# A change to a kernel

A Trainium2 kernel in Tile. Each change is traced through the code before it is run; then its result is given, and at the end why.

## The inputs

From the reference program:

~~~python
D_MODEL = 2048
BATCH = 1
SEQ = 256
DEPTH = 2
HEAD_DIM = 64
RWKV_HEADS = 16
NSA_HEADS = 16
D_RWKV = RWKV_HEADS * HEAD_DIM
D_NSA = NSA_HEADS * HEAD_DIM
D_MIX = D_RWKV + D_NSA
DECAY_LORA = 96
AAA_LORA = 96
MV_LORA = 64
GATE_LORA = 256
GN_EPS = 64e-5
NSA_KV_HEADS = 4
NSA_KV = NSA_KV_HEADS * HEAD_DIM
CMP_BLOCK = 32
CMP_STRIDE = 16
CMP_HIDDEN = 256
SEL_BLOCK = 64
N_SELECT = 8
WINDOW = 512
Q_BLOCK = 128
ROPE_THETA = 10000.0
NEG = -1e30
FORCE = 1e4
D_FF = 4 * D_MODEL
LN_EPS = 1e-5
DN_ALPHA = (2 * DEPTH) ** 0.25
DN_BETA = (8 * DEPTH) ** -0.25
RWKV_COLS = 3 * D_RWKV + DECAY_LORA + AAA_LORA + GATE_LORA
NSA_COLS = D_NSA + 6 * NSA_KV + 3 * NSA_HEADS
IN_COLS = RWKV_COLS + NSA_COLS
kernel_name = "hymba_rwkv7_nsa_deepnorm_adaln"
_drawn_inputs = setup_inputs
def setup_inputs(seed: int = 0) -> dict:
    key = jax.random.key(seed)
    keys = iter(jax.random.split(key, 40))
    nrm = lambda shape, s: jax.random.normal(next(keys), shape, jnp.float32) * s
    unif = lambda shape, lo, hi: jax.random.uniform(next(keys), shape, jnp.float32, lo, hi)
    L, D = DEPTH, D_MODEL
    return {
        "x": nrm((BATCH, SEQ, D), 1.0),
        "c": nrm((BATCH, D), 1.0),
        "w_ada": nrm((L, D, 6 * D), 0.2 * D ** -0.5),
        "b_ada": nrm((L, 6 * D), 0.02),
        "w_in": nrm((L, D, IN_COLS), D ** -0.5),
        "rwkv_mu": unif((L, RWKV_COLS), 0.0, 1.0),
        "rwkv_w0": unif((L, D_RWKV), -6.5, -1.5),
        "rwkv_w2": nrm((L, DECAY_LORA, D_RWKV), 0.5 * DECAY_LORA ** -0.5),
        "rwkv_a0": nrm((L, D_RWKV), 0.1),
        "rwkv_a2": nrm((L, AAA_LORA, D_RWKV), 0.5 * AAA_LORA ** -0.5),
        "rwkv_g2": nrm((L, GATE_LORA, D_RWKV), GATE_LORA ** -0.5),
        "rwkv_k_k": 0.85 + nrm((L, D_RWKV), 0.05),
        "rwkv_k_a": 1.0 + nrm((L, D_RWKV), 0.05),
        "rwkv_r_k": nrm((L, RWKV_HEADS, HEAD_DIM), 0.1),
        "rwkv_lnx_g": 1.0 + nrm((L, D_RWKV), 0.05),
        "rwkv_lnx_b": nrm((L, D_RWKV), 0.02),
        "rwkv_v0": nrm((L - 1, D_RWKV), 0.1),
        "rwkv_v1": nrm((L - 1, D_RWKV, MV_LORA), D_RWKV ** -0.5),
        "rwkv_v2": nrm((L - 1, MV_LORA, D_RWKV), 0.5 * MV_LORA ** -0.5),
        "nsa_cmp_pos": nrm((L, 2, CMP_BLOCK, HEAD_DIM), 0.1),
        "nsa_cmp_w1": nrm((L, 2, CMP_BLOCK * HEAD_DIM, CMP_HIDDEN), (CMP_BLOCK * HEAD_DIM) ** -0.5),
        "nsa_cmp_w2": nrm((L, 2, CMP_HIDDEN, HEAD_DIM), CMP_HIDDEN ** -0.5),
        "w_out": nrm((L, D_MIX, D), DN_BETA * D_MIX ** -0.5),
        "ln1_g": 1.0 + nrm((L, D), 0.05),
        "ln1_b": nrm((L, D), 0.02),
        "mlp_w1": nrm((L, D, D_FF), D ** -0.5),
        "mlp_w2": nrm((L, D_FF, D), DN_BETA * D_FF ** -0.5),
        "ln2_g": 1.0 + nrm((L, D), 0.05),
        "ln2_b": nrm((L, D), 0.02),
    }
def setup_inputs(seed=0):
    import zlib
    import numpy as np
    out = dict(_drawn_inputs(seed))
    spreads = {}
    factors = {'rwkv_w2': 8.0,
     'rwkv_a0': 6.341,
     'rwkv_k_k': 6.233,
     'rwkv_k_a': 5.112,
     'rwkv_lnx_g': 5.844,
     'rwkv_lnx_b': 8.0,
     'rwkv_v0': 8.0,
     'nsa_cmp_pos': 5.565}
    for name, (base, spread) in spreads.items():
        noise = np.random.default_rng([zlib.crc32(name.encode()), seed]).standard_normal(out[name].shape)
        drawn = base * np.exp(spread * noise) if base else spread * noise
        out[name] = __import__('jax').numpy.asarray(drawn.astype(out[name].dtype))
    for name, factor in factors.items():
        out[name] = (out[name] * factor).astype(out[name].dtype)
    return out
~~~

## The kernel

This version passes the check below. Parts that the changes do not touch are left out, as marked.

~~~python
import math
from contextlib import ExitStack
import numpy as np
import concourse.bacc as bacc
import concourse.bass as bass
import concourse.tile as tile
from concourse import mybir
from concourse.bass_utils import run_bass_kernel_spmd
FT = mybir.dt.float32
FR = mybir.dt.float32r
I32 = mybir.dt.int32
AF = mybir.ActivationFunctionType
OP = mybir.AluOpType
PSUM = bass.MemoryType.PSUM
D, T, NL, FF = 2048, 256, 2, 8192
ALPHA = float((2 * NL) ** 0.25)
LN_EPS, GN_EPS = 1e-5, 64e-5
NEG = -1e30
NC_CMP = 15
LAM = -0.5 * math.exp(-0.5)
KORD = [0, 1, 2, 3, 8, 9, 10, 11, 12, 13, 14, 15, 4, 5, 6, 7]
PAIRS = [(4 * (2 * (j // 4)) + j % 4, 4 * (2 * (j // 4) + 1) + j % 4) for j in range(8)]
VOFF, _o = {}, 0
for _n, _w in (("bada", 96), ("mu", 28), ("w0", 8), ("a0", 8), ("kk", 8), ("ka", 8), ("rk", 8), ("lg", 8), ("lb", 8),
               ("v0", 8), ("l1g", 16), ("l1b", 16), ("l2g", 16), ("l2b", 16)):
    VOFF[_n] = (_o, _w)
    _o += _w
NV = _o
COFF, _o = {}, 0
for _n, _w in (("ident", 128), ("o1024", 1), ("bones", 128), ("cent", 128), ("rot", 128), ("cos", 256), ("sin", 256),
               ("rmask", 128), ("one", 1), ("amask", 256), ("cadd", 32), ("cmul", 32), ("hind", 2), ("hind64", 32),
               ("o2048", 1)):
    COFF[_n] = (_o, _w)
    _o += _w
NCST = _o
def constants():
    f = np.float32
    c = np.zeros((128, NCST), f)
    def put(n, v):
        o, w = COFF[n]
        c[:, o:o + w] = v
# ... lines 42 to 47 left out
    rot = np.zeros((128, 128), f)
# ... lines 49 to 55 left out
    put("cos", np.tile(np.cos(ang).T, (4, 1)))
    put("sin", np.tile(np.sin(ang).T, (4, 1)))
# ... lines 58 to 62 left out
    tt = p[:, None, None] + 128 * np.arange(2)[None, :, None]
    ok = (16 * np.arange(16)[None, None] + 31 <= tt) & (np.arange(16) < NC_CMP)[None, None]
    put("cadd", np.where(ok, f(0), f(NEG)).reshape(128, 32))
    put("cmul", ok.astype(f).reshape(128, 32))
    hi = (p[:, None] // 64 == np.arange(2)[None]).astype(f)
    put("hind", hi)
    put("hind64", np.einsum("xh,pq->xpqh", hi / f(64), np.eye(4, dtype=f)).reshape(128, 32))
    put("o2048", f(1.0 / 2048))
    return c
def lay_out(a):
    f = np.float32
# ... lines 74 to 82 left out
    RW, NB = 3520, 3520 + 1024
# ... lines 84 to 100 left out
    def normal(w):
        l, k, n = w.shape
        return w.reshape(l, k // 1024, 8, 128, n // 128, 128).transpose(0, 4, 1, 3, 2, 5).reshape(l, -1, 128, 1024)
    def kout(w, g):
        l, k, n = w.shape
        return w.reshape(l, k // (128 * g), g, 128, n).transpose(0, 1, 3, 2, 4).reshape(l, -1, 128, g * n)
# ... lines 107 to 109 left out
    rows = list(range(1024)) + [1024 + h * 64 + d for j in range(8) for h in PAIRS[j] for d in range(64)]
# ... lines 111 to 117 left out
    vec = np.zeros((NL, 128, NV), f)
    def put(n, v, l=slice(None)):
        o, wd = VOFF[n]
        vec[l, :, o:o + wd] = v
# ... lines 122 to 139 left out
    pos = a["nsa_cmp_pos"].reshape(NL, 2, 16, 2, 64).transpose(0, 4, 1, 3, 2).reshape(NL, 64, 64)
    out["pos"] = np.concatenate([pos, pos], 1)
    return {k: np.ascontiguousarray(v, dtype=f) for k, v in out.items()}
def tile_trunk(tc, ap, outT, dbg=None):
    nc = tc.nc
    V, A, G, PE, SY = nc.vector, nc.scalar, nc.gpsimd, nc.tensor, nc.sync
    with ExitStack() as ctx:
        sb = ctx.enter_context(tc.tile_pool(name="sb", bufs=1))
        psp = ctx.enter_context(tc.tile_pool(name="psp", bufs=1, space=PSUM))
        drp = ctx.enter_context(tc.tile_pool(name="drp", bufs=1, space=bass.MemoryType.DRAM))
        BUFS = {"S": 52, "OG": 4, "wf": 4, "wh": 2, "wl": 2, "UR": 8, "TM": 8, "BK": 8, "SV": 2, "QB": 2, "ZV": 2, "Us": 2, "rk": 4, "sh": 2,
                "loa": 1, "loc": 1, "sm": 2, "PT": 2, "pc": 2, "tya": 6, "tyc": 6, "tyn": 8,}
        def st(tag, shape, dt=FT, name=None):
            if dbg is not None:
                dbg.setdefault("_sz", {})
                dbg["_sz"][tag] = max(dbg["_sz"].get(tag, 0), int(np.prod(shape[1:])) * 4 * BUFS.get(tag, 1))
            return sb.tile(shape, dt, name=name or tag, tag=tag, bufs=BUFS.get(tag, 1))
        def slab(dt=FT, name="slab"):
            return st("S", [128, T], dt, name)
        def mx(th, shape, name="mx"):
            return psp.tile(shape, FT, name=name, tag="mx" + th, bufs=1 if th in "mn" else 2)
        def accb(shape, name="acc", tag="acc"):
            return psp.tile(shape, FT, name=name, tag=tag, bufs=2)
        def tiny(th, n, dt=FT):
            return st("ty" + th, [128, n], dt)
        cst = st("cst", [128, NCST])
        SY.dma_start(cst, ap["cst"])
        cs = lambda n: cst[:, COFF[n][0]:COFF[n][0] + COFF[n][1]]
        ident = cs("ident")
        Dt = st("Dt", [128, 32, 32])
        G.memset(Dt, 0.0)
        ax_d = drp.tile([128, 16, T], FT, name="ax_d")
        v_d = [drp.tile([128, 8, T], FT, name=f"v_d{l}") for l in range(NL)]
        def mm(o, l, r, start=True, stop=True):
            PE.matmul(o, l, r, start=start, stop=stop, skip_group_check=True)
        def dump(name, t):
            if dbg and name in dbg:
                SY.dma_start(dbg[name], t)
        def split(hi_src, lo_src=None):
            hi, lo = slab(FR, "hi"), slab(FR, "lo")
            A.copy(hi, hi_src)
            V.tensor_sub(lo, lo_src if lo_src is not None else hi_src, hi.bitcast(FT))
            return hi, lo
        def unit(src):
            wf = st("wf", [128, 1024])
            SY.dma_start(wf, src)
# ... lines 186 to 189 left out
            return wh, wl
        def mm3(o, w, x, first, last):
            (wh, wl), (xh, xl) = w, x
            mm(o, wh, xh, first, False)
            mm(o, wl, xh, False, False)
            mm(o, wh, xl, False, last)
        fill, done, count = [None], [0], [0]
        def block(src, u0, xs, evict, rot=False):
            bank = accb([128, 2, T])
            acc = bank[:, 0]
            for u in range(2):
                wh, wl = unit(src[u0 + u])
                for k in range(8):
                    s = slice(k * 128, k * 128 + 128)
                    mm3(acc, (wh[:, s], wl[:, s]), xs[u * 8 + k], u + k == 0, u * 8 + k == 15)
                if fill[0]:
                    fill[0](1)
                count[0] += 1
            with tc.high_priority(500000):
                evict(acc, bank[:, 1]) if rot else evict(acc)
        def kouter(src, u0, xs, evict, wide=False):
            accs = [accb([128, 2, T], tag=t) for t in ("acc", "acc", "mxc", "mxc", "mxa", "mxa")[:6 if wide else 4]]
            for kt in range(16):
                if wide and kt % 2 == 0:
                    wide(kt // 2)
                wh, wl = unit(src[u0 + kt])
                for b in range(8):
                    s = slice(b * 128, b * 128 + 128)
                    mm3(accs[b // 2][:, b % 2], (wh[:, s], wl[:, s]), xs(kt), kt == 0 and b % 2 == 0, kt == 15)
                if wide and kt % 2 == 1:
                    wh, wl = unit(src[u0 + 16 + kt // 2])
                    for k in (kt - 1, kt):
                        for b in range(4):
                            s = slice(k % 2 * 512 + b * 128, k % 2 * 512 + b * 128 + 128)
                            mm3(accs[4 + b // 2][:, b % 2], (wh[:, s], wl[:, s]), xs(k), k == 0 and b % 2 == 0, k == 15)
            with tc.high_priority(500000):
                for b in range(12 if wide else 8):
                    evict(b, accs[b // 2][:, b % 2])
        def rsqrt(y, v, t):
            V.tensor_scalar(y.bitcast(I32), v.bitcast(I32), -0.5, 1597463007.0, op0=OP.mult, op1=OP.add)
            for _ in range(3):
                V.tensor_mul(t, y, y)
                V.scalar_tensor_tensor(t, t, -0.5, v, op0=OP.mult, op1=OP.mult)
                V.scalar_tensor_tensor(y, t, 1.5, y, op0=OP.add, op1=OP.mult)
        def head_rsqrt(th, sq, ind, floor):
# ... lines 235 to 241 left out
            v, y, t = tiny(th, 4), tiny(th, 4), tiny(th, 4)
            V.tensor_scalar(v, tp.rearrange("p a b -> p (a b)"), floor, None, op0=OP.max)
            rsqrt(y, v, t)
            ex = st("ex" + th, [128, 4, 64])
            V.tensor_copy(ex, y[:, :, None].to_broadcast([128, 4, 64]))
            b = mx(th, [128, T], "rb")
            for i in range(2):
                mm(b[:, i * 128:i * 128 + 128], ex[:, 2 * i:2 * i + 2].rearrange("p a b -> p (a b)"), ident)
            return b
        vecs, mods = [], []
        for l in range(NL):
            v = st(f"vec{l}", [128, NV])
            SY.dma_start(v, ap["vec"][l])
            vecs.append(v)
            mods.append((st(f"mod{l}", [128, 96]), st(f"modh{l}", [128, 96])))
        def vc(l, n, i=None, w=1):
            o, wd = VOFF[n]
            return vecs[l][:, o:o + wd] if i is None else vecs[l][:, o + i:o + i + w]
        def cond_half(h):
            cb, th = st("SV", [128, 1024], name="cond"), st("QB", [128, 1024], name="condt")
            src = ap["c"]
            SY.dma_start(cb, bass.AP(tensor=src.tensor, offset=src.offset + h * 1024, ap=[[0, 128], [1, 1024]]))
            A.activation(th, cb, AF.Tanh, scale=0.5)
            V.scalar_tensor_tensor(cb, th, 1.0, cb, op0=OP.add, op1=OP.mult)
            return cb
# ... lines 267 to 273 left out
        MODG = {n: i * 16 for i, n in enumerate(("sh_m", "sc_m", "gt_m", "sh_f", "sc_f", "gt_f"))}
        def md(l, n, i=0, w=16):
            return mods[l][0][:, MODG[n] + i:MODG[n] + i + w]
        cT, cTt = st("cT", [128, 16]), tiny("n", 16)
        SY.dma_start(cT, ap["cT"])
        A.activation(cTt, cT, AF.Tanh, scale=0.5)
        V.scalar_tensor_tensor(cT, cTt, 1.0, cT, op0=OP.add, op1=OP.mult)
        V.tensor_scalar(cT, cT, 0.5, None, op0=OP.mult)
        one_sc = st("osc0", [128, 16])
        hs = []
        def ada_pe(src, u0, dst, bank, tag, n, gs):
            gv = bank([128, 512], "gv")
            for u in range(16 // n):
                w = st(tag, [128, n, 512], name="wap")
                part = src[u0 + u * n // 2].rearrange("p (a b) -> p a b", a=2)
                SY.dma_start(w, part if n == 2 else part[:, u % 2:u % 2 + 1])
                for k in range(n):
                    kt = u * n + k
                    r = slice(kt % 4 * 32, kt % 4 * 32 + 32)
                    mm(gv[r], cT[:, kt:kt + 1].to_broadcast([128, 32]), w[:, k], kt < 4, kt >= 12)
                yield
            w = 512 // len(gs)
            for i, g in enumerate(gs):
                gs[i] = st(g, [128, w], name="gs")
                A.copy(gs[i], gv[:, i * w:i * w + w])
            gt = gv.rearrange("p (a b) -> p a b", a=4)
            for i in range(4):
                PE.transpose(gt[:, i], gs[i * 128 // w][:, i * 128 % w:i * 128 % w + 128], ident)
            V.tensor_reduce(dst, gt[:, :, 0:128:32], axis=mybir.AxisListType.X, op=OP.add)
        def first(g):
            m4 = tiny("n", 4)
            for _ in ada_pe(ap["wad0"], 8 * g, m4, lambda *a: mx("nm"[g % 2], *a), "UR", 1, ["QN"]):
                pass
            ks = slice(2 * g, 2 * g + 2)
            V.tensor_add(md(0, "sh_m")[:, ks], m4[:, 0:2], vc(0, "bada", MODG["sh_m"] + 2 * g, 2))
            V.tensor_add(md(0, "sc_m")[:, ks], m4[:, 2:4], vc(0, "bada", MODG["sc_m"] + 2 * g, 2))
            V.tensor_scalar(one_sc[:, ks], md(0, "sc_m")[:, ks], 1.0, None, op0=OP.add)
            for kt in (2 * g, 2 * g + 1):
                x = st("BK", [128, T], name="xin")
                SY.dma_start(x, ap["xT"][:, kt])
                hi, lo, h = slab(FR, "hhi"), slab(FR, "hlo"), st("sh", [128, T + 1], name="h")
                A.activation(hi, x, AF.Identity, bias=md(0, "sh_m", kt, 1), scale=one_sc[:, kt:kt + 1])
                V.tensor_scalar(h[:, :T], x, one_sc[:, kt:kt + 1], md(0, "sh_m", kt, 1), op0=OP.mult, op1=OP.add)
                V.tensor_sub(lo, h[:, :T], hi.bitcast(FT))
                hs.append((hi, lo))
        for l in range(NL):
# ... lines 320 to 325 left out
            win = ap["win"][l]
            def shifted(acc, b, dst):
                t = st("sh", [128, T + 1], name="sht")
                G.memset(t[:, 0:1], 0.0)
                A.mul(t[:, 1:T + 1], acc, vc(l, "mu", b))
                V.scalar_tensor_tensor(dst, acc, omu[:, b:b + 1], t[:, 0:T], op0=OP.mult, op1=OP.add)
            lora, vT, rkt = {}, [None] * 8, {}
            def ev0(b, acc):
                t = st(f"lx{b}", [128, T]) if b < 4 else slab(name="vT") if b < 12 else st("rk", [128, T])
                shifted(acc, b, t)
# ... lines 336 to 487 left out
            def rwkv_c(H):
                SV = H["SV"]
# ... lines 490 to 494 left out
                for c in range(4):
# ... lines 496 to 505 left out
                    ZV = [st(f"ZV", [128, 4, 64]) for _ in range(2)]
# ... lines 507 to 533 left out
            def rwkv_out(H, half):
# ... lines 535 to 551 left out
                for p in range(4):
                    og, pi = H["og"][p], half * 4 + p
                    g2 = st("loc", [128, 256], name="g2")
                    SY.dma_start(g2, ap["g2"][l, pi])
                    ex = st("exc", [128, 2, 2, 64])
                    V.tensor_copy(ex, y.rearrange("p (a b) -> p a b", a=2)[:, :, 2 * p:2 * p + 2, None].to_broadcast([128, 2, 2, 64]))
                    rb = mx("c", [128, 2, T], "rb")
                    for i in range(2):
                        mm(rb[:, 0, i * 128:i * 128 + 128], ex[:, i].rearrange("p a b -> p (a b)"), ident)
                    mm(rb[:, 1], g2[:, 0:128], lora[2], True, False)
                    mm(rb[:, 1], g2[:, 128:256], lora[3], False, True)
                    V.tensor_mul(og, og, rb[:, 0])
                    V.tensor_scalar(og, og, vc(l, "lg", pi), vc(l, "lb", pi), op0=OP.mult, op1=OP.add)
                    V.tensor_add(og, og, H["bv"][p])
                    mix[pi] = H["bv"][p]
                    V.tensor_mul(mix[pi], og, rb[:, 1])
            def half_in(half):
                H = {"UR": [[None] * 2 for _ in range(4)], "TM": [[None] * 2 for _ in range(4)], "BK": [[None] * 2 for _ in range(4)],
# ... lines 570 to 578 left out
            def half_out(half, H):
                rwkv_b(H)
                rwkv_c(H)
                rwkv_out(H, half)
# ... lines 583 to 591 left out
            def extra(n):
                for _ in range(n):
                    next(ada_gen, None)
                    done[0] += 1
            fill[0] = extra if l == 0 else None
            half_out(0, half_in(0))
            def rope(acc, rp, dst):
                x = st("n1", [128, T], name="rx")
                A.copy(x, acc)
# ... lines 601 to 607 left out
            for kv in range(2):
                for gp in range(2):
                    t = slab(name="cin")
                    cin[kv][gp] = t
                    block(win, u, hs, lambda acc, rp, t=t: rope(acc, rp, t) if kv == 0 else A.copy(t, acc), True)
                    u += 2
            pos = st("pos", [128, 2, 2, 16])
            SY.dma_start(pos, ap["pos"][l].rearrange("p (a b c) -> p a b c", a=2, b=2))
            cw2 = st("cw2", [128, 2, 2, 64])
            SY.dma_start(cw2, ap["cw2"][l].rearrange("p (a b c) -> p a b c", a=2, b=2))
            kcd = st("kcd", [128, 2, 16])
            vcb = st("vcb", [64, 2, 128])
            G.memset(vcb, 0.0)
            def compress_in(kv):
                kcp = st("QN", [128, 16, 4, NC_CMP], name="kcp")
                for g in range(4):
                    rows = slice((g % 2) * 64, (g % 2) * 64 + 64)
                    for jj in range(2):
                        src = cin[kv][g // 2]
                        s = bass.AP(tensor=src.tensor, offset=src[rows, jj:jj + 1].offset, ap=[[src.ap[0][0], 64], [2, 16], [16, NC_CMP]])
                        V.tensor_add(kcp[jj * 64:jj * 64 + 64, :, g], s, pos[rows, kv, jj, :, None].to_broadcast([64, 16, NC_CMP]))
                return kcp
            def compress(kv, kcp):
                hid = mx("n", [128, 2, 64], "hid")
                for q in range(4):
                    w = st("wf", [128, 4, 256], name="cw1")
                    SY.dma_start(w, ap["cw1"][l, kv, q].rearrange("p (a b) -> p a b", a=4))
                    for j in range(4):
                        for b in range(2):
                            mm(hid[:, b, 0:60], w[:, j, b * 128:b * 128 + 128], kcp[:, 4 * q + j].rearrange("p g c -> p (g c)"),
                               q + j + b == 0, q * 4 + j == 15)
                x, y = st("cg1", [128, 2, 60]), st("cg2", [128, 2, 60])
                A.copy(x, hid[:, :, 0:60])
                A.activation(y, x, AF.Square)
                V.tensor_scalar(y, y, 0.044715, 1.0, op0=OP.mult, op1=OP.add)
                V.tensor_mul(y, y, x)
                A.activation(y, y, AF.Tanh, scale=math.sqrt(2.0 / math.pi))
                V.scalar_tensor_tensor(x, y, 1.0, x, op0=OP.add, op1=OP.mult)
                if kv == 0:
                    kp = mx("n", [128, 2, 16], "kp")
                    for g in range(4):
                        o = kp[(g % 2) * 64:(g % 2) * 64 + 64, g // 2, 0:NC_CMP]
                        for b in range(2):
                            mm(o, cw2[:, 0, b], x[:, b, g * NC_CMP:(g + 1) * NC_CMP], b == 0, b == 1)
                    A.mul(kcd[:, :, 0:NC_CMP], kp[:, :, 0:NC_CMP], 0.5)
                else:
                    vp = mx("n", [64, 2, 64], "vp2")
                    for g in range(4):
                        o = vp[(g % 2) * 32:(g % 2) * 32 + NC_CMP, g // 2]
                        for b in range(2):
                            mm(o, x[:, b, g * NC_CMP:(g + 1) * NC_CMP], cw2[:, 1, b], b == 0, b == 1)
                    for h in range(2):
                        A.mul(vcb[h * 32:h * 32 + NC_CMP, :, h * 64:h * 64 + 64], vp[h * 32:h * 32 + NC_CMP], 0.5)
            Kd = [[None] * 2 for _ in range(2)]
            kcp = compress_in(0)
            for br in range(2):
                for gp in range(2):
                    t = slab(name="Kd")
                    Kd[br][gp] = t
                    block(win, u, hs, lambda acc, rp, t=t: rope(acc, rp, t), True)
                    u += 2
# ... lines 669 to 688 left out
            for i in range(2):
                Vt.append([slab(name="Vt") for _ in range(2)])
                for a in range(2):
                    A.copy(Vt[i][a], va[i][:, a * T:a * T + T])
            def attend(j, q):
                gp = j // 4
                pc = st("pc", [128, 2, 2, 32])
                G.memset(pc, 0.0)
                for h in range(2):
                    rows = slice(h * 64, h * 64 + 64)
                    s = mx("n", [128, 2, 16], "cs")
                    for i in range(2):
                        mm(s[:, i, 0:NC_CMP], q[rows, i * 128:i * 128 + 128], kcd[rows, gp, 0:NC_CMP])
                    V.tensor_add(pc[:, :, h, 0:NC_CMP], s[:, :, 0:NC_CMP], cs("cadd").rearrange("p (a b) -> p a b", a=2)[:, :, 0:NC_CMP])
                pv = pc[:, :, :, 0:NC_CMP]
                m, sm = tiny("n", 4), tiny("n", 4)
                m4 = m.rearrange("p (a b) -> p a b", a=2)
                V.tensor_reduce(m4, pv, axis=mybir.AxisListType.X, op=OP.max)
                V.tensor_sub(pv, pv, m4[:, :, :, None].to_broadcast([128, 2, 2, NC_CMP]))
                A.activation(pv, pv, AF.Exp, scale=0.125)
                s4 = sm.rearrange("p (a b) -> p a b", a=2)
                V.tensor_reduce(s4, pv, axis=mybir.AxisListType.X, op=OP.add)
                V.reciprocal(sm, sm)
                gj = gates[:, :, j * 6:j * 6 + 6].rearrange("p a (h b) -> p a h b", b=3)
                V.tensor_mul(s4, s4, gj[:, :, :, 0])
                V.tensor_mul(pv, pv, s4[:, :, :, None].to_broadcast([128, 2, 2, NC_CMP]))
                cm = cs("cmul").rearrange("p (a b) -> p a b", a=2)[:, :, None, 0:NC_CMP].to_broadcast([128, 2, 2, NC_CMP])
                V.tensor_mul(pv, pv, cm)
                ct = mx("m", [64, T], "ct")
                for i in range(2):
                    PE.transpose(ct[:, i * 128:i * 128 + 128], pc[:, i].rearrange("p a b -> p (a b)"), ident)
                cts = st("a5", [64, T], name="cts")
                A.copy(cts, ct)
                o = mx("a", [128, T], "ot")
                mm(o, vcb[:, gp], cts, True, False)
                for br in range(2):
                    for h in range(2):
                        rows = slice(h * 64, h * 64 + 64)
                        s = mx("n", [128, 384], "sc")
                        mm(s[:, 0:128], q[rows, 0:128], Kd[br][gp][rows, 0:128])
                        mm(s[:, 128:384], q[rows, 128:256], Kd[br][gp][rows])
                        P = st("a9" if (j * 4 + br * 2 + h) % 3 == 2 else "sm", [128, 384], name="P")
                        m, z = tiny("n", 2), tiny("n", 2)
                        am = cs("amask")
                        V.tensor_tensor_reduce(P[:, 0:128], s[:, 0:128], am[:, 128:256], -0.125, 3e38, OP.add, OP.min, m[:, 0:1])
                        V.tensor_tensor_reduce(P[:, 128:384], s[:, 128:384], am, -0.125, 3e38, OP.add, OP.min, m[:, 1:2])
                        A.activation(P[:, 0:128], P[:, 0:128], AF.Exp, bias=m[:, 0:1], scale=-1.0, accum_out=z[:, 0:1])
                        A.activation(P[:, 128:384], P[:, 128:384], AF.Exp, bias=m[:, 1:2], scale=-1.0, accum_out=z[:, 1:2])
                        V.reciprocal(z, z)
                        V.tensor_mul(z, z, gj[:, :, h, 1 + br])
                        V.tensor_scalar(P[:, 0:128], P[:, 0:128], z[:, 0:1], None, op0=OP.mult)
                        V.tensor_scalar(P[:, 128:384], P[:, 128:384], z[:, 1:2], None, op0=OP.mult)
                        pt = mx("m", [128, 384], "pt")
                        for i in range(3):
                            PE.transpose(pt[:, i * 128:i * 128 + 128], P[:, i * 128:i * 128 + 128], ident)
                        pts = st("PT", [128, 384], name="pts")
                        (A.copy if h == 0 else V.tensor_copy)(pts, pt)
                        g = gp * 2 + h
                        mm(o[rows, 0:T], Vt[0][br][:, g * 64:g * 64 + 64], pts[:, 0:256], False, False)
                        mm(o[rows, 128:T], Vt[1][br][:, g * 64:g * 64 + 64], pts[:, 256:384], False, True)
                mix[8 + j] = q
                A.copy(q, o)
# ... lines 751 to 759 left out
            if dbg:
                for j in range(16):
                    if f"mixh{l}" in dbg:
                        SY.dma_start(dbg[f"mixh{l}"][:, j], mix[j][0].bitcast(FT))
                        SY.dma_start(dbg[f"mixl{l}"][:, j], mix[j][1].bitcast(FT))
            def norm_start():
                return {"t": [], "s0": None, "sd": None, "sq": None}
            def add_sq(N, d):
                x = st("a7", [128, T], name="d2")
                if N["sq"] is None:
                    N["sq"] = st("a3", [128, T], name="sq")
                    A.activation(N["sq"], d, AF.Square)
                else:
                    A.activation(x, d, AF.Square)
                    V.tensor_add(N["sq"], N["sq"], x)
            def norm_add(N, t):
                m = len(N["t"])
                N["t"].append(t)
                if m == 1:
                    N["s0"] = st("a1", [128, T], name="s0")
                    V.tensor_add(N["s0"], N["t"][0], t)
                elif 1 < m < 8:
                    V.tensor_add(N["s0"], N["s0"], t)
                if m == 7:
                    mp = mx("n", [128, T], "m0p")
                    mm(mp, cs("o1024").to_broadcast([128, 128]), N["s0"])
                    N["m0"] = st("a2", [128, T], name="m0")
                    A.copy(N["m0"], mp)
                    for x in N["t"]:
                        V.tensor_sub(x, x, N["m0"])
                        add_sq(N, x)
                elif m >= 8:
                    V.tensor_sub(t, t, N["m0"])
                    if N["sd"] is None:
                        N["sd"] = st("a5", [128, T], name="sd")
                        V.tensor_copy(N["sd"], t)
                    else:
                        V.tensor_add(N["sd"], N["sd"], t)
                    add_sq(N, t)
            def norm_end(N, emit):
                rows = mx("n", [1, 2, T], "lrow")
                mm(rows[:, 0], cs("o2048"), N["sd"])
                mm(rows[:, 1], cs("o2048"), N["sq"])
                rs = st("a9", [1, 2, T], name="lrow")
                A.copy(rs, rows)
                tp = mx("m", [128, 2, 2], "ltp")
                for a in range(2):
                    for i in range(2):
                        PE.transpose(tp[:, a, i:i + 1], rs[:, a, i * 128:i * 128 + 128], ident[0:1, 0:1])
                dm, v, t, ab = (tiny("n", n) for n in (2, 2, 2, 4))
                V.tensor_copy(dm, tp[:, 0])
                V.tensor_mul(t, dm, dm)
                V.tensor_sub(v, tp[:, 1], t)
                V.tensor_scalar(v, v, LN_EPS, None, op0=OP.add)
                rsqrt(ab[:, 0:2], v, t)
                V.tensor_mul(ab[:, 2:4], ab[:, 0:2], dm)
                AB = mx("n", [128, 2, 2, 128], "AB")
                for a in range(2):
                    for i in range(2):
                        mm(AB[:, a, i], ab[:, 2 * a + i:2 * a + i + 1].to_broadcast([128, 128]), ident)
                fl = lambda x: x.rearrange("p a b -> p (a b)")
                for m in range(16):
                    d = N["t"][m]
                    V.tensor_mul(d, d, fl(AB[:, 0]))
                    V.tensor_sub(d, d, fl(AB[:, 1]))
                    emit(m, d)
            def affine(n, g, b, sc, sh):
                dvv = st("aff", [128, 4, 16], name=n)
                o = tiny("n", 16)
                V.tensor_scalar(o, sc, 1.0, None, op0=OP.add)
                V.tensor_mul(dvv[:, 0], g, o)
                V.tensor_mul(dvv[:, 1], b, o)
                V.tensor_add(dvv[:, 1], dvv[:, 1], sh)
                V.tensor_scalar(dvv[:, 2], g, ALPHA, None, op0=OP.mult)
                V.tensor_scalar(dvv[:, 3], b, ALPHA, None, op0=OP.mult)
                return dvv
            def modulated(m, xn, dv4, hs):
                hi, lo, h = slab(FR, "hhi"), slab(FR, "hlo"), st("sh", [128, T + 1], name="h")
                A.activation(hi, xn, AF.Identity, bias=dv4[:, 1, m:m + 1], scale=dv4[:, 0, m:m + 1])
# ... lines 839 to 843 left out
            N = norm_start()
            res = [st("UR", [128, 2, T], name="res") for _ in range(8)]
            def ev_out(m, acc):
                x = st("BK", [128, T], name="axr")
                if l == 0:
                    SY.dma_start(x, ap["xT"][:, m])
                    A.mul(x, x, ALPHA)
                else:
                    SY.dma_start(x, ax_d[:, m])
                t = res[m // 2][:, m % 2]
                V.scalar_tensor_tensor(t, acc, og1[:, m:m + 1], x, op0=OP.mult, op1=OP.add)
                norm_add(N, t)
            wout = ap["wout"][l]
            if l > 0:
                kouter(wout, 0, lambda kt: mix[kt], ev_out)
            for m in range(8 if l > 0 else 0, 16):
                block(wout, 2 * m, mix, lambda acc: ev_out(m, acc))
            dv4 = affine("aff1", vc(l, "l1g"), vc(l, "l1b"), md(l, "sc_f"), md(l, "sh_f"))
            hs = []
            def emit1(m, xn):
                modulated(m, xn, dv4, hs)
                A.activation(xn, xn, AF.Identity, bias=dv4[:, 3, m:m + 1], scale=dv4[:, 2, m:m + 1])
            norm_end(N, emit1)
            if dbg and f"h{l}" in dbg:
                for m in range(16):
                    SY.dma_start(dbg[f"h{l}"][:, m], hs[m][0].bitcast(FT))
            ada_todo = []
            cc = [cond_half(0), cond_half(1)]
            ada_todo = [(0, b) for b in range(80, 96)] + [(1, b) for b in range(80)] if l == 0 else [(1, b) for b in range(80, 96)]
            def some_ada(n):
                for _ in range(n):
                    if ada_todo:
                        al, b = ada_todo.pop(0)
                        for h in range(2):
                            ada(al, b, h, cc[h])
            y = [st("TM", [128, 2, T], name="y") for _ in range(8)]
            og2 = st("og2", [128, 16])
            N = norm_start()
            w1, w2 = ap["w1"][l], ap["w2"][l]
            for g in range(4):
                hid = [None] * 16
                def ev_hid(b, acc):
                    t = st("sh", [128, T + 1], name="relu2")
                    A.activation(t[:, :T], acc, AF.Relu)
# ... lines 888 to 899 left out
                for m in range(16):
                    yt = y[m // 2][:, m % 2]
                    def ev_y(acc):
                        if g == 0:
                            A.copy(yt, acc)
                        elif g < 3:
                            V.tensor_add(yt, yt, acc)
                        else:
                            V.tensor_add(yt, yt, acc)
                            if m == 0:
                                V.tensor_scalar(og2, md(l, "gt_f"), 1.0, None, op0=OP.add)
                            t = res[m // 2][:, m % 2]
                            V.scalar_tensor_tensor(t, yt, og2[:, m:m + 1], t, op0=OP.mult, op1=OP.add)
                            norm_add(N, t)
                    block(w2, g * 32 + 2 * m, hid, ev_y)
                    some_ada(1)
            some_ada(200)
            if l == 0:
                dv4 = affine("aff2", vc(l, "l2g"), vc(l, "l2b"), md(1, "sc_m"), md(1, "sh_m"))
                hs = []
                def emit2(m, xn):
                    modulated(m, xn, dv4, hs)
                    A.activation(xn, xn, AF.Identity, bias=dv4[:, 3, m:m + 1], scale=dv4[:, 2, m:m + 1])
                    SY.dma_start(ax_d[:, m], xn)
                norm_end(N, emit2)
            else:
                def emit3(m, xn):
                    V.tensor_scalar(xn, xn, vc(l, "l2g", m), vc(l, "l2b", m), op0=OP.mult, op1=OP.add)
                    SY.dma_start(outT[:, m], xn)
                norm_end(N, emit3)
def kernel(**inputs):
    arrays = lay_out(inputs)
    nc = bacc.Bacc("TRN2", target_bir_lowering=False, num_devices=1)
    aps = {n: nc.dram_tensor("in_" + n, a.shape, FT, kind="ExternalInput").ap() for n, a in arrays.items()}
    outT = nc.dram_tensor("outT", (128, 16, T), FT, kind="ExternalOutput").ap()
    with tile.TileContext(nc) as tc:
        tile_trunk(tc, aps, outT)
    r = run_bass_kernel_spmd(nc, [{"in_" + n: a for n, a in arrays.items()}], core_ids=[0])
    o = np.asarray(r.results[0]["outT"])
    return np.ascontiguousarray(o.transpose(1, 0, 2).reshape(D, T).T)[None]
~~~

## The check

Each version is built for the chip and then run in the instruction-level simulator with its race detector on. The run must end, and the outputs must be finite and agree with the reference within bounds. A version can fail by a data race, a semaphore race, a deadlock, NaN or inf, wrong values, a read of memory that it has not written, or a refusal by the build. The simulator fills memory that was never written with NaN and refuses most reads of bytes that still belong to an earlier tile. Tile gives a tile its slot at its first write; tiles of one tag take their slots in the order in which the code first writes them, while other ready work may be reordered; a deadlock over slots is found when the kernel is built.

## Change 1, to the kernel above

~~~diff
--- before.py
+++ after.py
@@ -29,7 +29,7 @@
 COFF, _o = {}, 0
 for _n, _w in (("ident", 128), ("o1024", 1), ("bones", 128), ("cent", 128), ("rot", 128), ("cos", 256), ("sin", 256),
                ("rmask", 128), ("one", 1), ("amask", 256), ("cadd", 32), ("cmul", 32), ("hind", 2), ("hind64", 32),
-               ("o2048", 1)):
+               ("o2048", 1), ("hm", 2)):
     COFF[_n] = (_o, _w)
     _o += _w
 NCST = _o
@@ -67,6 +67,7 @@
     hi = (p[:, None] // 64 == np.arange(2)[None]).astype(f)
     put("hind", hi)
     put("hind64", np.einsum("xh,pq->xpqh", hi / f(64), np.eye(4, dtype=f)).reshape(128, 32))
+    put("hm", (p[:, None] // 16 == np.arange(2)[None]).astype(f) / f(2))
     put("o2048", f(1.0 / 2048))
     return c
 def lay_out(a):
@@ -194,7 +195,7 @@
             mm(o, wl, xh, False, False)
             mm(o, wh, xl, False, last)
         fill, done, count = [None], [0], [0]
-        def block(src, u0, xs, evict, rot=False):
+        def block(src, u0, xs, evict, rot=False, prio=500000):
             bank = accb([128, 2, T])
             acc = bank[:, 0]
             for u in range(2):
@@ -205,7 +206,7 @@
                 if fill[0]:
                     fill[0](1)
                 count[0] += 1
-            with tc.high_priority(500000):
+            with tc.high_priority(prio):
                 evict(acc, bank[:, 1]) if rot else evict(acc)
         def kouter(src, u0, xs, evict, wide=False):
             accs = [accb([128, 2, T], tag=t) for t in ("acc", "acc", "mxc", "mxc", "mxa", "mxa")[:6 if wide else 4]]
@@ -246,7 +247,7 @@
             V.tensor_copy(ex, y[:, :, None].to_broadcast([128, 4, 64]))
             b = mx(th, [128, T], "rb")
             for i in range(2):
-                mm(b[:, i * 128:i * 128 + 128], ex[:, 2 * i:2 * i + 2].rearrange("p a b -> p (a b)"), ident)
+                PE.transpose(b[:, i * 128:i * 128 + 128], ex[:, 2 * i:2 * i + 2].rearrange("p a b -> p (a b)"), ident)
             return b
         vecs, mods = [], []
         for l in range(NL):
@@ -302,8 +303,9 @@
             V.tensor_reduce(dst, gt[:, :, 0:128:32], axis=mybir.AxisListType.X, op=OP.add)
         def first(g):
             m4 = tiny("n", 4)
-            for _ in ada_pe(ap["wad0"], 8 * g, m4, lambda *a: mx("nm"[g % 2], *a), "UR", 1, ["QN"]):
-                pass
+            with tc.high_priority(500000):
+                for _ in ada_pe(ap["wad0"], 8 * g, m4, lambda *a: mx("nm"[g % 2], *a), "UR", 1, ["QN"]):
+                    pass
             ks = slice(2 * g, 2 * g + 2)
             V.tensor_add(md(0, "sh_m")[:, ks], m4[:, 0:2], vc(0, "bada", MODG["sh_m"] + 2 * g, 2))
             V.tensor_add(md(0, "sc_m")[:, ks], m4[:, 2:4], vc(0, "bada", MODG["sc_m"] + 2 * g, 2))
@@ -557,7 +559,7 @@
                     V.tensor_copy(ex, y.rearrange("p (a b) -> p a b", a=2)[:, :, 2 * p:2 * p + 2, None].to_broadcast([128, 2, 2, 64]))
                     rb = mx("c", [128, 2, T], "rb")
                     for i in range(2):
-                        mm(rb[:, 0, i * 128:i * 128 + 128], ex[:, i].rearrange("p a b -> p (a b)"), ident)
+                        PE.transpose(rb[:, 0, i * 128:i * 128 + 128], ex[:, i].rearrange("p a b -> p (a b)"), ident)
                     mm(rb[:, 1], g2[:, 0:128], lora[2], True, False)
                     mm(rb[:, 1], g2[:, 128:256], lora[3], False, True)
                     V.tensor_mul(og, og, rb[:, 0])
@@ -615,49 +617,55 @@
             SY.dma_start(pos, ap["pos"][l].rearrange("p (a b c) -> p a b c", a=2, b=2))
             cw2 = st("cw2", [128, 2, 2, 64])
             SY.dma_start(cw2, ap["cw2"][l].rearrange("p (a b c) -> p a b c", a=2, b=2))
-            kcd = st("kcd", [128, 2, 16])
-            vcb = st("vcb", [64, 2, 128])
-            G.memset(vcb, 0.0)
+            kcd = st("kcd", [128, 2, 2, 16])
+            G.memset(kcd, 0.0)
+            vcb = st("vcb", [32, 2, 128])
             def compress_in(kv):
-                kcp = st("QN", [128, 16, 4, NC_CMP], name="kcp")
+                kcp = st("QN", [128, 16, 4, 16], name="kcp")
+                G.memset(kcp[:, :, :, NC_CMP:16], 0.0)
                 for g in range(4):
                     rows = slice((g % 2) * 64, (g % 2) * 64 + 64)
                     for jj in range(2):
                         src = cin[kv][g // 2]
                         s = bass.AP(tensor=src.tensor, offset=src[rows, jj:jj + 1].offset, ap=[[src.ap[0][0], 64], [2, 16], [16, NC_CMP]])
-                        V.tensor_add(kcp[jj * 64:jj * 64 + 64, :, g], s, pos[rows, kv, jj, :, None].to_broadcast([64, 16, NC_CMP]))
+                        V.tensor_add(kcp[jj * 64:jj * 64 + 64, :, g, 0:NC_CMP], s, pos[rows, kv, jj, :, None].to_broadcast([64, 16, NC_CMP]))
                 return kcp
             def compress(kv, kcp):
-                hid = mx("n", [128, 2, 64], "hid")
+                hid = mx("n", [128, 256], "hid")
                 for q in range(4):
                     w = st("wf", [128, 4, 256], name="cw1")
                     SY.dma_start(w, ap["cw1"][l, kv, q].rearrange("p (a b) -> p a b", a=4))
                     for j in range(4):
-                        for b in range(2):
-                            mm(hid[:, b, 0:60], w[:, j, b * 128:b * 128 + 128], kcp[:, 4 * q + j].rearrange("p g c -> p (g c)"),
-                               q + j + b == 0, q * 4 + j == 15)
-                x, y = st("cg1", [128, 2, 60]), st("cg2", [128, 2, 60])
-                A.copy(x, hid[:, :, 0:60])
-                A.activation(y, x, AF.Square)
+                        o = j % 2 * 64
+                        mm(hid[o:o + 64], kcp[:, 4 * q + j].rearrange("p g c -> p (g c)"), w[:, j], q * 4 + j < 2, q * 4 + j > 13)
+                xr, y = slab(name="xr"), slab(name="gy")
+                xr, y = xr[0:64], y[0:64]
+                A.copy(xr, hid[64:128])
+                V.tensor_add(xr, xr, hid[0:64])
+                A.activation(y, xr, AF.Square)
                 V.tensor_scalar(y, y, 0.044715, 1.0, op0=OP.mult, op1=OP.add)
-                V.tensor_mul(y, y, x)
+                V.tensor_mul(y, y, xr)
                 A.activation(y, y, AF.Tanh, scale=math.sqrt(2.0 / math.pi))
-                V.scalar_tensor_tensor(x, y, 1.0, x, op0=OP.add, op1=OP.mult)
+                V.scalar_tensor_tensor(xr, y, 1.0, xr, op0=OP.add, op1=OP.mult)
+                xt = mx("n", [128, 2, 64], "xt")
+                for b in range(2):
+                    PE.transpose(xt[:, b], xr[:, b * 128:b * 128 + 128], ident[0:64, 0:64])
+                x = st("cg1", [128, 2, 64])
+                A.copy(x, xt)
                 if kv == 0:
                     kp = mx("n", [128, 2, 16], "kp")
                     for g in range(4):
-                        o = kp[(g % 2) * 64:(g % 2) * 64 + 64, g // 2, 0:NC_CMP]
                         for b in range(2):
-                            mm(o, cw2[:, 0, b], x[:, b, g * NC_CMP:(g + 1) * NC_CMP], b == 0, b == 1)
-                    A.mul(kcd[:, :, 0:NC_CMP], kp[:, :, 0:NC_CMP], 0.5)
+                            mm(kp[g % 2 * 64:g % 2 * 64 + 64, g // 2], cw2[:, 0, b], x[:, b, g * 16:g * 16 + 16], b == 0, b == 1)
+                    for h in range(2):
+                        A.mul(kcd[h * 64:h * 64 + 64, :, h], kp[h * 64:h * 64 + 64], 0.5)
                 else:
-                    vp = mx("n", [64, 2, 64], "vp2")
-                    for g in range(4):
-                        o = vp[(g % 2) * 32:(g % 2) * 32 + NC_CMP, g // 2]
+                    vp = mx("n", [32, 2, 64], "vp2")
+                    for gp in range(2):
                         for b in range(2):
-                            mm(o, x[:, b, g * NC_CMP:(g + 1) * NC_CMP], cw2[:, 1, b], b == 0, b == 1)
+                            mm(vp[:, gp], x[:, b, gp * 32:gp * 32 + 32], cw2[:, 1, b], b == 0, b == 1)
                     for h in range(2):
-                        A.mul(vcb[h * 32:h * 32 + NC_CMP, :, h * 64:h * 64 + 64], vp[h * 32:h * 32 + NC_CMP], 0.5)
+                        A.activation(vcb[:, :, h * 64:h * 64 + 64], vp, AF.Copy, scale=cs("hm")[0:32, h:h + 1])
             Kd = [[None] * 2 for _ in range(2)]
             kcp = compress_in(0)
             for br in range(2):
@@ -692,32 +700,29 @@
                     A.copy(Vt[i][a], va[i][:, a * T:a * T + T])
             def attend(j, q):
                 gp = j // 4
-                pc = st("pc", [128, 2, 2, 32])
-                G.memset(pc, 0.0)
-                for h in range(2):
-                    rows = slice(h * 64, h * 64 + 64)
-                    s = mx("n", [128, 2, 16], "cs")
-                    for i in range(2):
-                        mm(s[:, i, 0:NC_CMP], q[rows, i * 128:i * 128 + 128], kcd[rows, gp, 0:NC_CMP])
-                    V.tensor_add(pc[:, :, h, 0:NC_CMP], s[:, :, 0:NC_CMP], cs("cadd").rearrange("p (a b) -> p a b", a=2)[:, :, 0:NC_CMP])
-                pv = pc[:, :, :, 0:NC_CMP]
+                pc = st("pc", [128, 2, 2, 16])
+                s = mx("n", [128, 2, 2, 16], "cs")
+                for i in range(2):
+                    mm(s[:, i].rearrange("p a b -> p (a b)"), q[:, i * 128:i * 128 + 128], kcd[:, gp].rearrange("p a b -> p (a b)"))
+                mask = lambda n: cs(n).rearrange("p (a b) -> p a b", a=2)[:, :, None, :].to_broadcast([128, 2, 2, 16])
+                V.tensor_add(pc, s, mask("cadd"))
+                pv = pc
                 m, sm = tiny("n", 4), tiny("n", 4)
                 m4 = m.rearrange("p (a b) -> p a b", a=2)
                 V.tensor_reduce(m4, pv, axis=mybir.AxisListType.X, op=OP.max)
-                V.tensor_sub(pv, pv, m4[:, :, :, None].to_broadcast([128, 2, 2, NC_CMP]))
+                V.tensor_sub(pv, pv, m4[:, :, :, None].to_broadcast([128, 2, 2, 16]))
                 A.activation(pv, pv, AF.Exp, scale=0.125)
                 s4 = sm.rearrange("p (a b) -> p a b", a=2)
                 V.tensor_reduce(s4, pv, axis=mybir.AxisListType.X, op=OP.add)
                 V.reciprocal(sm, sm)
                 gj = gates[:, :, j * 6:j * 6 + 6].rearrange("p a (h b) -> p a h b", b=3)
                 V.tensor_mul(s4, s4, gj[:, :, :, 0])
-                V.tensor_mul(pv, pv, s4[:, :, :, None].to_broadcast([128, 2, 2, NC_CMP]))
-                cm = cs("cmul").rearrange("p (a b) -> p a b", a=2)[:, :, None, 0:NC_CMP].to_broadcast([128, 2, 2, NC_CMP])
-                V.tensor_mul(pv, pv, cm)
-                ct = mx("m", [64, T], "ct")
+                V.tensor_mul(pv, pv, s4[:, :, :, None].to_broadcast([128, 2, 2, 16]))
+                V.tensor_mul(pv, pv, mask("cmul"))
+                ct = mx("m", [32, T], "ct")
                 for i in range(2):
                     PE.transpose(ct[:, i * 128:i * 128 + 128], pc[:, i].rearrange("p a b -> p (a b)"), ident)
-                cts = st("a5", [64, T], name="cts")
+                cts = st("a5", [32, T], name="cts")
                 A.copy(cts, ct)
                 o = mx("a", [128, T], "ot")
                 mm(o, vcb[:, gp], cts, True, False)
@@ -765,11 +770,11 @@
             def norm_start():
                 return {"t": [], "s0": None, "sd": None, "sq": None}
             def add_sq(N, d):
-                x = st("a7", [128, T], name="d2")
                 if N["sq"] is None:
                     N["sq"] = st("a3", [128, T], name="sq")
                     A.activation(N["sq"], d, AF.Square)
                 else:
+                    x = st("a7", [128, T], name="d2")
                     A.activation(x, d, AF.Square)
                     V.tensor_add(N["sq"], N["sq"], x)
             def norm_add(N, t):
@@ -790,38 +795,53 @@
                         add_sq(N, x)
                 elif m >= 8:
                     V.tensor_sub(t, t, N["m0"])
-                    if N["sd"] is None:
+                    if m == 8:
                         N["sd"] = st("a5", [128, T], name="sd")
                         V.tensor_copy(N["sd"], t)
-                    else:
+                    elif m < 15:
                         V.tensor_add(N["sd"], N["sd"], t)
-                    add_sq(N, t)
-            def norm_end(N, emit):
-                rows = mx("n", [1, 2, T], "lrow")
-                mm(rows[:, 0], cs("o2048"), N["sd"])
-                mm(rows[:, 1], cs("o2048"), N["sq"])
-                rs = st("a9", [1, 2, T], name="lrow")
-                A.copy(rs, rows)
-                tp = mx("m", [128, 2, 2], "ltp")
-                for a in range(2):
-                    for i in range(2):
-                        PE.transpose(tp[:, a, i:i + 1], rs[:, a, i * 128:i * 128 + 128], ident[0:1, 0:1])
-                dm, v, t, ab = (tiny("n", n) for n in (2, 2, 2, 4))
-                V.tensor_copy(dm, tp[:, 0])
-                V.tensor_mul(t, dm, dm)
-                V.tensor_sub(v, tp[:, 1], t)
-                V.tensor_scalar(v, v, LN_EPS, None, op0=OP.add)
-                rsqrt(ab[:, 0:2], v, t)
-                V.tensor_mul(ab[:, 2:4], ab[:, 0:2], dm)
-                AB = mx("n", [128, 2, 2, 128], "AB")
-                for a in range(2):
-                    for i in range(2):
-                        mm(AB[:, a, i], ab[:, 2 * a + i:2 * a + i + 1].to_broadcast([128, 128]), ident)
+                    if m < 15:
+                        add_sq(N, t)
+                if m == 14:
+                    rows = N["rows"] = mx("n", [1, 2, T], "lrow")
+                    mm(rows[:, 0], cs("o2048"), N["sd"], True, False)
+                    mm(rows[:, 1], cs("o2048"), N["sq"], False, False)
+            def norm_end(N, emit, last=False):
+                with tc.high_priority(3000000):
+                    rows = N["rows"]
+                    sq = st("a7", [128, T], name="d2")
+                    A.activation(sq, N["t"][15], AF.Square)
+                    mm(rows[:, 0], cs("o2048"), N["t"][15], False, True)
+                    mm(rows[:, 1], cs("o2048"), sq, False, True)
+                    rs = st("a9", [1, 2, T], name="lrow")
+                    A.copy(rs, rows)
+                    tp = mx("m", [128, 2, 2], "ltp")
+                    for a in range(2):
+                        for i in range(2):
+                            PE.transpose(tp[:, a, i:i + 1], rs[:, a, i * 128:i * 128 + 128], ident[0:1, 0:1])
+                    dm, v, t, ab = (tiny("n", n) for n in (2, 2, 2, 4))
+                    A.activation(t, tp[:, 0], AF.Square)
+                    V.tensor_copy(dm, tp[:, 0])
+                    V.scalar_tensor_tensor(v, tp[:, 1], LN_EPS, t, op0=OP.add, op1=OP.subtract)
+                    rsqrt(ab[:, 0:2], v, t)
+                    V.tensor_mul(ab[:, 2:4], ab[:, 0:2], dm)
+                    AB = mx("n", [128, 2, 2, 128], "AB")
+                    for a in range(2):
+                        for i in range(2):
+                            PE.transpose(AB[:, a, i], ab[:, 2 * a + i:2 * a + i + 1].to_broadcast([128, 128]), ident)
                 fl = lambda x: x.rearrange("p a b -> p (a b)")
+                A_, B_ = fl(AB[:, 0]), fl(AB[:, 1])
+                if last:
+                    cp = st("SV", [128, 2, T], name="ABs")
+                    A.copy(cp.rearrange("p a b -> p (a b)"), AB.rearrange("p a i b -> p (a i b)"))
                 for m in range(16):
                     d = N["t"][m]
-                    V.tensor_mul(d, d, fl(AB[:, 0]))
-                    V.tensor_sub(d, d, fl(AB[:, 1]))
+                    if last and m % 4 == 3:
+                        G.tensor_mul(d, d, cp[:, 0])
+                        G.tensor_sub(d, d, cp[:, 1])
+                    else:
+                        V.tensor_mul(d, d, A_)
+                        V.tensor_sub(d, d, B_)
                     emit(m, d)
             def affine(n, g, b, sc, sh):
                 dvv = st("aff", [128, 4, 16], name=n)
@@ -857,7 +877,7 @@
             if l > 0:
                 kouter(wout, 0, lambda kt: mix[kt], ev_out)
             for m in range(8 if l > 0 else 0, 16):
-                block(wout, 2 * m, mix, lambda acc: ev_out(m, acc))
+                block(wout, 2 * m, mix, lambda acc: ev_out(m, acc), prio=3000000 if m == 15 else 500000)
             dv4 = affine("aff1", vc(l, "l1g"), vc(l, "l1b"), md(l, "sc_f"), md(l, "sh_f"))
             hs = []
             def emit1(m, xn):
@@ -870,8 +890,11 @@
             ada_todo = []
             cc = [cond_half(0), cond_half(1)]
             ada_todo = [(0, b) for b in range(80, 96)] + [(1, b) for b in range(80)] if l == 0 else [(1, b) for b in range(80, 96)]
+            quota = [0.0, len(ada_todo) / 118]
             def some_ada(n):
-                for _ in range(n):
+                quota[0] += n * quota[1]
+                while quota[0] >= 1:
+                    quota[0] -= 1
                     if ada_todo:
                         al, b = ada_todo.pop(0)
                         for h in range(2):
@@ -911,9 +934,9 @@
                             t = res[m // 2][:, m % 2]
                             V.scalar_tensor_tensor(t, yt, og2[:, m:m + 1], t, op0=OP.mult, op1=OP.add)
                             norm_add(N, t)
-                    block(w2, g * 32 + 2 * m, hid, ev_y)
+                    block(w2, g * 32 + 2 * m, hid, ev_y, prio=3000000 if g * 16 + m == 63 else 500000)
                     some_ada(1)
-            some_ada(200)
+            some_ada(1000)
             if l == 0:
                 dv4 = affine("aff2", vc(l, "l2g"), vc(l, "l2b"), md(1, "sc_m"), md(1, "sh_m"))
                 hs = []
@@ -924,9 +947,9 @@
                 norm_end(N, emit2)
             else:
                 def emit3(m, xn):
-                    V.tensor_scalar(xn, xn, vc(l, "l2g", m), vc(l, "l2b", m), op0=OP.mult, op1=OP.add)
+                    A.activation(xn, xn, AF.Identity, bias=vc(l, "l2b", m), scale=vc(l, "l2g", m))
                     SY.dma_start(outT[:, m], xn)
-                norm_end(N, emit3)
+                norm_end(N, emit3, True)
 def kernel(**inputs):
     arrays = lay_out(inputs)
     nc = bacc.Bacc("TRN2", target_bir_lowering=False, num_devices=1)
~~~

### Trace

1. The diff hunk by hunk.
- COFF gains `("hm", 2)`, and `put("hm", ...)` fills it.
- `block` gains `prio`.
- `head_rsqrt`, `rwkv_out` and `norm_end` turn identity matmuls into `PE.transpose`.
- `first` wraps the `ada_pe` loop in high priority.
- `kcd` becomes [128,2,2,16] with a memset. `vcb` becomes [32,2,128] without one.
- `kcp` (tag QN) is padded to 16. `hid` becomes [128,256] on mxn. `xr` and `gy` take tag S, `xt` takes mxn, and `cg2` goes.
- `attend` uses one block-diagonal score matmul; `pc` is [128,2,2,16], `ct` and `cts` are [32,T].
- `add_sq` allocates a7 later. `norm_add` opens `rows` (mxn) at m == 14, and `norm_end` closes it.
- The last norm copies AB to tag SV and gives every fourth m to GpSimd.
- `some_ada` gets a `quota`. The final flush is `some_ada(1000)`. `emit3` moves to ScalarE.

2. `hm`: 128 partitions by 2; p//16 == h gives 0.5 for partitions 0-15 (h=0) and 16-31 (h=1). NCST follows from the same loop, so the DMA of `cst` covers it.

3. Transposes: `ex` slices are [128,128] fp32 and the outputs are fp32 in PSUM, so out[j,p] = in[p,j], as the matmul against `ident` gave. For AB the input is one column with step 0, giving out[j,p] = ab[p]. Could a transpose spoil `rb[:, 1]`? A transpose clears the bank's bits, but it is written before `mm(rb[:, 1], ..., True, False)`, and one tile's TensorE accesses keep queue order. It closes.

4. `hid`: trips q*4+j = 0 and 1 start at partitions 0 and 64, which are different quadrants, so neither clears the other. Trip 7 (j=3) goes to 64. Trips 14 and 15 stop at 0 and 64. Even and odd terms are summed by `A.copy(xr, hid[64:128])` and `V.tensor_add(xr, xr, hid[0:64])`, the add having one PSUM input. The pad column of `kcp` is memset to zero, so its hid row is 0 and its gelu is 0. `xt` reuses the single mxn slot after both reads of `hid`. Two extra S slabs are short-lived; whether all 52 slots are held there depends partly on left-out lines.

5. `kp` and `vp`: each (g) or (gp) group finishes before the next `start`, and a start clears bits, not data. `kcd[h*64:h*64+64, :, h]` is [64,2,16], the same as `kp[h*64:...]`; the off-diagonal blocks stay zero from the memset. `vcb` is written in both column halves on all 32 partitions, so no unwritten byte remains. An activation Copy with a [32,1] scale is what ScalarE takes as a pointer scale.

6. `attend`: the score matmul is K=128, M=128, N=32. `cadd` column 15 is NEG, so its exponential is 0 for rows with a valid block. For rows with none, all 16 entries become 1/16 times gate, and `cmul` zeroes them. Row h*16+c of `cts` matches row h*16+c of `vcb`.

7. Norm sums: `sd` holds t8..t14 and `sq` holds t0..t14 when m == 14 issues `rows`. `rows[:, 0]` starts with True; `rows[:, 1]` finds its bits clear and overwrites. `norm_end` adds t15 to both. Is mxn (one slot) needed in between? Block 15 uses acc, and `affine` uses tyn. `ada` is left out. The next visible mxn tile is AB, after `A.copy(rs, rows)`. ScalarE and VectorE both read `tp`, and same-bank pairs of two engines in one tile are serialized.

8. Last norm: `cp` takes an SV slot, held until then by `cc`. All `ada` calls precede it in the code, so the slot can be freed. The GpSimd operands `d` and `cp` are both SBUF, which is legal. The PSUM source is read by ScalarE and VectorE only.

9. `some_ada`: `quota = [0.0, len(ada_todo) / 118]`. For l == 0, 96/118 = 0.8136 per call. For l == 1, `ada_todo` is `[(1, b) for b in range(80, 96)]`, so 16/118 = 0.1356 per call. Previously the first 16 calls consumed these 16. Is `gt_f` complete when it is read? MODG puts `gt_f` at 5*16 = 80..95, exactly these columns. The reader is `V.tensor_scalar(og2, md(l, "gt_f"), 1.0, None, op0=OP.add)`, over all 16 columns, run in `ev_y` at g == 3, m == 0.

10. Counting calls before that read. `block(w2, ...)` runs `ev_y` before its own `some_ada(1)`. The printed calls before it are 3 × 16 = 48, giving 48 × 0.1356 = 6.5, so 6 columns. The w1 loop lies in left-out lines. If it calls once for each of 16 blocks in four groups, that adds 64: 112 × 0.1356 = 15.2, so 15 columns, and column 95 is missing. If group 0 has only 8 such calls, 104 × 0.1356 = 14.1, so 14 columns. All 16 need about 118 calls before g == 3, m == 0, while 16 more printed calls follow it. A divisor of 118 looks like the whole phase's total, and the total would have to be about 134.

11. Does anything else write those columns of `mod1` earlier? At l == 0 the list holds `(1, b) for b in range(80)`, which stops at 79. `first` writes layer 0 only. The remaining (1, 94), (1, 95) come from later calls or `some_ada(1000)`, after the read in program order. Tile orders the later write behind the read, not ahead of it, so no scheduling repairs this.

12. For l == 0 the first 16 list items are (0, 80..95); 48 calls already give 39 items, so that layer closes.

13. Consequence: `mod1` has its own single-slot tag, so the missing columns hold the NaN fill. `og2[:, 15]` (or 14 and 15) is NaN, then `V.scalar_tensor_tensor(t, yt, og2[:, m:m + 1], t, ...)` makes t15 NaN, and the norm spreads it to every output.

14. Weighing: compression, attention and norm rewrites close on the printed lines. The quota fault is certain on every schedule unless unseen w1 lines supply far more calls. The first symptom expected is NaN from the unwritten `gt_f` columns in layer 1; a report as an unwritten read is the near alternative.

Verdict before the run: it produces NaN or inf (chance of passing: 22 in 100).

### Result

The version read memory that it had not written, or went out of bounds.

~~~text
RuntimeError: Attempt to read data for sbuf tensor mod1_76 (id: 12) accessed memory that's partially uninitialized
~~~

## Trying a fix

Steps 9 to 11 found this fault: `mod1` in the message is layer 1's modulation tile, and `og2` reads its columns 80 to 95 before the slower quota has filled the last ones. The remaining columns must be written before group 3's first `block` call.

~~~diff
--- before.py
+++ after.py
@@ -923,4 +923,6 @@
                 for m in range(16):
                     yt = y[m // 2][:, m % 2]
+                    if g == 3 and m == 0:
+                        some_ada(1000)
                     def ev_y(acc):
                         if g == 0:
~~~

The drain adds 1000 × 16/118, about 135 units, in layer 1 and about 813 in layer 0, more than either list holds, so every `gt_f` column is written before `og2` in program order. It adds no tile kind and keeps the pacing before it. The remaining risks are the final norm on GpSimd with `cp`, its values, and the unseen body of `ada`, whose slots the burst takes sooner; layer 0 has already exercised most other changes. Chance of passing: 87 in 100.

The patched version passed the check.

The pass confirms that filling `gt_f` before the `og2` read cures the fault; it was not run on a chip. "Must be written before group 3's first `block` call" is stricter than needed: they must precede the `og2` read in its `ev_y`. The patch gives up spreading in group 3 in both layers, though only layer 1 needed it. A faster layer 1 rate in `quota`, 16/48 by the printed calls, would be another place.

## Why change 1 failed

The deciding rule comes from the code: a queued write must come before its reader in program order, since Tile orders a later write behind the read and does not move it ahead. Before the change `some_ada(1)` popped one column per call, so layer 1's list was done after 16 calls, well before group 3.

On a chip (not run) the read would take leftover SBUF bytes and scale the last residual tiles wrongly, since Tile orders the later writes behind it.

The trace in hindsight. The cause was reached, but the first symptom was misnamed. Steps 9 to 11 decided it and hold.

Step 14 is false in "The first symptom expected is NaN": the simulator refused the read of `mod1` itself, so the NaN chain of step 13 was not run.

Step 10 rested on the left-out w1 calls. The failure bears out that they do not bring the total before the read to about 118; the pass of the patched version does not count them, since its drain works for any number.

Step 3's "clears the bank's bits" is what the Trainium skill's PSUM page gives for transposes of 1- and 2-byte elements; applying it to these fp32 outputs was a guess. Step 4's S slots and step 7's mxn slot rested partly on unseen lines, so step 14's "close on the printed lines" says too much; the patched version built and passed with them.

To carry over. When a change spreads queued writes over a phase by a rate, count, for each queued item, the calls made before its first reader, not the calls in the whole phase, and do it for each layer's own list.
